# A change to a kernel

A Trainium2 kernel in Tile. Each change is traced through the code before it is run; then its result is given, and at the end why.

## The reference

~~~python
import jax, jax.numpy as jnp
from jax import lax
import numpy as np
D_MODEL = 1024
BATCH = 1
SEQ = 1024
DEPTH = 1
CHUNK = 64
MIX_WIDTH = D_MODEL
CONV_WIDTH = MIX_WIDTH // 2
RET_WIDTH = MIX_WIDTH - CONV_WIDTH
RET_HEADS = 4
RET_HEAD_DIM = RET_WIDTH // RET_HEADS
CONV_KERNEL = 31
D_FF = 4 * D_MODEL
ROPE_BASE = 10000.0
EPS = 1e-6
IN_WIDTH = 2 * CONV_WIDTH + 4 * RET_WIDTH
kernel_name = "hybrid_conv_retention_encoder"
def rms_norm(x, g):
    xf = x.astype(jnp.float32)
    y = xf * lax.rsqrt(jnp.mean(xf * xf, axis=-1, keepdims=True) + EPS)
    return (y * g.astype(jnp.float32)).astype(x.dtype)
def layer_norm(x, g, b):
    xf = x.astype(jnp.float32)
    mu = jnp.mean(xf, axis=-1, keepdims=True)
    var = jnp.mean(jnp.square(xf - mu), axis=-1, keepdims=True)
    y = (xf - mu) * lax.rsqrt(var + EPS)
    return (y * g.astype(jnp.float32) + b.astype(jnp.float32)).astype(x.dtype)
def conv_group(u, w_dw, b_dw, ln_g, ln_b):
    a, gate = jnp.split(u, 2, axis=-1)
    h = a * jax.nn.sigmoid(gate)
    h = lax.conv_general_dilated(
        h, w_dw[:, None, :], window_strides=(1,),
        padding=[(CONV_KERNEL - 1, 0)],
        dimension_numbers=("NWC", "WIO", "NWC"),
        feature_group_count=CONV_WIDTH) + b_dw
    h = layer_norm(h, ln_g, ln_b)
    return jax.nn.silu(h)
def rotary(x, cos, sin):
    x1, x2 = jnp.split(x, 2, axis=-1)
    c = cos[None, :, None, :]
    s = sin[None, :, None, :]
    return jnp.concatenate([x1 * c - x2 * s, x1 * s + x2 * c], axis=-1)
def chunk_retention(q, k, v):
    b, s, h, d = q.shape
    n = s // CHUNK
    dt = q.dtype
    q = q.reshape(b, n, CHUNK, h, d)
    k = k.reshape(b, n, CHUNK, h, d)
    v = v.reshape(b, n, CHUNK, h, d)
    log_gamma = jnp.log(1.0 - jnp.exp2(-5.0 - jnp.arange(h, dtype=jnp.float32)))
    idx = jnp.arange(CHUNK, dtype=jnp.float32)
    dist = jnp.abs(idx[:, None] - idx[None, :])
    d_intra = jnp.exp(log_gamma[:, None, None] * dist[None]).astype(dt)
    w_key = jnp.exp(log_gamma[:, None] * (CHUNK - 1 - idx)[None]).astype(dt)
    w_qry = jnp.exp(log_gamma[:, None] * (idx + 1.0)[None]).astype(dt)
    g_chunk = jnp.exp(log_gamma * CHUNK).astype(dt)[None, :, None, None]
    scores = jnp.einsum("bnihd,bnjhd->bnhij", q, k) * d_intra
    o_intra = jnp.einsum("bnhij,bnjhe->bnihe", scores, v)
    kv = jnp.einsum("bnjhd,hj,bnjhe->nbhde", k, w_key, v)
    def step(state, kv_c):
        return state * g_chunk + kv_c, state
    _, s_prev = lax.scan(step, jnp.zeros((b, h, d, d), dt), kv)
    o_inter = jnp.einsum("bnihd,hi,nbhde->bnihe", q, w_qry, s_prev)
    return (o_intra + o_inter).reshape(b, s, h, d)
def retention_group(q, k, v, g, norm_g, cos, sin):
    b, s, _ = q.shape
    q = rotary(q.reshape(b, s, RET_HEADS, RET_HEAD_DIM), cos, sin)
    k = rotary(k.reshape(b, s, RET_HEADS, RET_HEAD_DIM), cos, sin) * (RET_HEAD_DIM ** -0.5)
    v = v.reshape(b, s, RET_HEADS, RET_HEAD_DIM)
    o = chunk_retention(q, k, v)
    o = rms_norm(o, norm_g.reshape(RET_HEADS, RET_HEAD_DIM))
    return o.reshape(b, s, RET_WIDTH) * jax.nn.silu(g)
def setup_inputs(seed: int = 0) -> dict:
    key = jax.random.key(seed)
    ks = jax.random.split(key, 16)
    f32 = jnp.float32
    nrm = lambda k, shape, scale: jax.random.normal(k, shape, f32) * scale
    return {
        "x": nrm(ks[0], (BATCH, SEQ, D_MODEL), 1.0),
        "norm1_g": 1.0 + nrm(ks[1], (DEPTH, D_MODEL), 0.02),
        "w_in": nrm(ks[2], (DEPTH, D_MODEL, IN_WIDTH), D_MODEL ** -0.5),
        "conv_w": nrm(ks[3], (DEPTH, CONV_KERNEL, CONV_WIDTH), CONV_KERNEL ** -0.5),
        "conv_b": nrm(ks[4], (DEPTH, CONV_WIDTH), 0.02),
        "conv_ln_g": 1.0 + nrm(ks[5], (DEPTH, CONV_WIDTH), 0.02),
        "conv_ln_b": nrm(ks[6], (DEPTH, CONV_WIDTH), 0.02),
        "ret_norm_g": 1.0 + nrm(ks[7], (DEPTH, RET_WIDTH), 0.02),
        "w_out": nrm(ks[8], (DEPTH, MIX_WIDTH, D_MODEL), MIX_WIDTH ** -0.5),
        "norm2_g": 1.0 + nrm(ks[9], (DEPTH, D_MODEL), 0.02),
        "w_ff1": nrm(ks[10], (DEPTH, D_MODEL, D_FF), D_MODEL ** -0.5),
        "w_ff2": nrm(ks[11], (DEPTH, D_FF, D_MODEL), D_FF ** -0.5),
        "final_g": 1.0 + nrm(ks[12], (D_MODEL,), 0.02),
    }
def reference(x, norm1_g, w_in, conv_w, conv_b, conv_ln_g, conv_ln_b, ret_norm_g,
              w_out, norm2_g, w_ff1, w_ff2, final_g):
    s = x.shape[1]
    pos = jnp.arange(s, dtype=jnp.float32)
    inv_freq = ROPE_BASE ** (-jnp.arange(0, RET_HEAD_DIM, 2, dtype=jnp.float32) / RET_HEAD_DIM)
    ang = pos[:, None] * inv_freq[None, :]
    cos = jnp.cos(ang).astype(x.dtype)
    sin = jnp.sin(ang).astype(x.dtype)
    split_at = [2 * CONV_WIDTH + i * RET_WIDTH for i in range(4)]
    for l in range(DEPTH):
        h = rms_norm(x, norm1_g[l])
        u = h @ w_in[l]
        u_conv, q, k, v, g = jnp.split(u, split_at, axis=-1)
        a_out = conv_group(u_conv, conv_w[l], conv_b[l], conv_ln_g[l], conv_ln_b[l])
        b_out = retention_group(q, k, v, g, ret_norm_g[l], cos, sin)
        x = x + jnp.concatenate([a_out, b_out], axis=-1) @ w_out[l]
        h = rms_norm(x, norm2_g[l])
        x = x + jnp.square(jax.nn.relu(h @ w_ff1[l])) @ w_ff2[l]
    return rms_norm(x, final_g)
_first_inputs = setup_inputs
def setup_inputs(seed=0):
    import zlib
    import numpy as np
    out = dict(_first_inputs(seed))
    spreads = {}
    factors = {'norm1_g': 2.859,
     'conv_b': 15.958,
     'conv_ln_g': 46.488,
     'conv_ln_b': 52.475,
     'ret_norm_g': 20.415,
     'norm2_g': 10.484,
     'final_g': 8.263}
    for name, (base, spread) in spreads.items():
        noise = np.random.default_rng([zlib.crc32(name.encode()), seed]).standard_normal(out[name].shape)
        drawn = base * np.exp(spread * noise) if base else spread * noise
        out[name] = __import__('jax').numpy.asarray(drawn.astype(out[name].dtype))
    for name, factor in factors.items():
        out[name] = (out[name] * factor).astype(out[name].dtype)
    return out
_narrow_inputs = setup_inputs
def setup_inputs(seed=0):
    out = dict(_narrow_inputs(seed))
    wider = {'conv_ln_g': 4.18, 'conv_ln_b': 3.82, 'ret_norm_g': 3.73, 'final_g': 3.23}
    for name, times in wider.items():
        mean = out[name].mean()
        out[name] = (mean + times * (out[name] - mean)).astype(out[name].dtype)
    return out
_drawn_inputs = setup_inputs
def setup_inputs(seed=0):
    import zlib
    import numpy as np
    out = dict(_drawn_inputs(seed))
    spreads = {}
    factors = {}
    for name, (base, spread) in spreads.items():
        noise = np.random.default_rng([zlib.crc32(name.encode()), seed]).standard_normal(out[name].shape)
        drawn = base * np.exp(spread * noise) if base else spread * noise
        out[name] = __import__('jax').numpy.asarray(drawn.astype(out[name].dtype))
    for name, factor in factors.items():
        out[name] = (out[name] * factor).astype(out[name].dtype)
    return out
~~~

## The kernel

This version passes the check below.

~~~python
from contextlib import ExitStack, contextmanager
import concourse.bass as bass
import concourse.tile as tile
from concourse import mybir
from concourse.masks import make_identity
from concourse._compat import with_exitstack
F32 = mybir.dt.float32
F32R = mybir.dt.float32r
BF16 = mybir.dt.bfloat16
AF = mybir.ActivationFunctionType
ALU = mybir.AluOpType
PSUM = bass.MemoryType.PSUM
P = 128
D = 1024
S = 1024
CW = 512
H = 4
KT = 31
PAD = KT - 1
CHUNK = 64
FF = 4096
EPS = 1e-6
ND = D // P
NB = S // P
NC = CW // P
NF = FF // P
HALF = 512
GB = 2
NG = NB // GB
@with_exitstack
def hybrid_layer_kernel(
    ctx: ExitStack,
    tc: tile.TileContext,
    x: bass.AP,
    x_cols: bass.AP,
    w_in: bass.AP,
    w_out: bass.AP,
    w1: bass.AP,
    w2: bass.AP,
    vecs: bass.AP,
    final_g: bass.AP,
    trig: bass.AP,
    decay: bass.AP,
    out: bass.AP,
):
    nc = tc.nc
    pool = lambda name, bufs, **kw: ctx.enter_context(tc.tile_pool(name=name, bufs=bufs, **kw))
    const = pool("const", 1)
    blkp = pool("blkp", NB)
    wp = pool("wp", 13)
    rawp = pool("rawp", 2)
    cp = pool("cp", 7)
    sp = pool("sp", 11)
    tiny = pool("tiny", 8)
    ps = pool("ps", 4, space=PSUM)
    pr = pool("pr", 4, space=PSUM)
    @contextmanager
    def background():
        kept = tc.cur_priority
        tc.cur_priority = kept + 1_000_000
        yield
        tc.cur_priority = kept
    ident = const.tile([P, P], F32, name="ident")
    make_identity(nc, ident)
    mhalf = const.tile([P, H], F32, name="mhalf")
    nc.gpsimd.memset(mhalf, -0.5)
    eps1 = const.tile([P, 1], F32, name="eps1")
    nc.gpsimd.memset(eps1, EPS)
    minus1 = const.tile([P, 1], F32, name="minus1")
    nc.gpsimd.memset(minus1, -1.0)
    NV = vecs.shape[1]
    vec = const.tile([P, NV], F32, name="vec")
    o = 0
    cols = {}
    for nm, n in (("n1", ND), ("n2", ND), ("lg", NC), ("lb", NC), ("rg", NC), ("cb", NC), ("cw", NC * KT)):
        cols[nm] = o
        o += n
    col = lambda nm, i: vec[:, cols[nm] + i : cols[nm] + i + 1]
    trg = const.tile([P, 2, NB, 64], F32, name="trg")
    dec = const.tile([P, H * P + 2 * H], F32, name="dec")
    mask = dec[:, 0 : H * P].rearrange("p (h t) -> p h t", h=H)
    vdec = dec[:, H * P : H * P + H]
    oeps = dec[:, H * P + H : H * P + 2 * H]
    gblk = [(1.0 - 2.0 ** (-5 - h)) ** P for h in range(H)]
    ordered = {mybir.EngineType.PE, mybir.EngineType.Activation, mybir.EngineType.DVE}
    def load_raw(src, spare=False):
        if spare:
            raw = cp.tile(list(src.shape), F32, tag="c", name="raw")
        else:
            raw = rawp.tile(list(src.shape), F32, tag="raw", name="raw")
        nc.sync.dma_start(raw, src)
        return raw
    def split(raw, scales, on_dve=False):
        w = wp.tile([P, 2] + list(raw.shape[1:]), F32R, tag="w", name="w")
        if scales is None:
            nc.scalar.activation(w[:, 0], raw, AF.Copy)
            nc.vector.tensor_tensor(w[:, 1], raw, w[:, 0].bitcast(F32), ALU.subtract)
        else:
            for i, s in enumerate(scales):
                if on_dve:
                    nc.vector.tensor_scalar(w[:, 0, i], raw[:, i], s, None, ALU.mult)
                else:
                    nc.scalar.activation(w[:, 0, i], raw[:, i], AF.Copy, scale=s)
                nc.vector.scalar_tensor_tensor(
                    w[:, 1, i], raw[:, i], s, w[:, 0, i].bitcast(F32), ALU.mult, ALU.subtract
                )
        return w
    def load_split(src, scales):
        return split(load_raw(src), scales)
    def mm3(acc, lh, ll, rh, rl, first, last):
        nc.tensor.matmul(acc, lhsT=lh, rhs=rh, start=first, stop=False)
        nc.tensor.matmul(acc, lhsT=lh, rhs=rl, start=False, stop=False)
        nc.tensor.matmul(acc, lhsT=ll, rhs=rh, start=False, stop=last)
    def rstd_of(var, scale, n=1):
        m = tiny.tile([P, H], F32, tag="m", name="m")
        nc.gpsimd.tensor_scalar(m[:, :n], var, scale, EPS, ALU.mult, ALU.add)
        r = tiny.tile([P, H], F32, tag="r", name="r")
        nc.gpsimd.tensor_tensor(r[:, :n], m[:, :n], mhalf[:, :n], ALU.pow)
        return r
    def mean_sq(src):
        tr = sp.tile([P, D], BF16, tag="s", name="trash")
        ss = tiny.tile([P, 1], F32, tag="ss1", name="ss")
        nc.scalar.activation(tr, src, AF.Square, scale=D**-0.5, accum_out=ss)
        return ss
    class Columns:
        def __init__(self):
            self.tiles = {}
        def new(self, h):
            for g in range(2):
                for k in range(2):
                    self.tiles[h, g, k] = wp.tile([P, 4, HALF], F32R, tag="w", name="cols")
        def quad(self, g, k, t):
            return self.tiles[t // 4, g, k][:, :, (t % 4) * P : (t % 4 + 1) * P]
        def block(self, d, k, t):
            return self.quad(d // 4, k, t)[:, d % 4]
        def half(self, d, k, h):
            return self.tiles[h, d // 4, k][:, d % 4]
    def columns_of(src, dst, t):
        if t % 4 == 0:
            dst.new(t // 4)
        for g in range(2):
            pt = pr.tile([P, 4, P], F32, tag="r", name="pt")
            for i in range(4):
                d = 4 * g + i
                nc.tensor.transpose(out=pt[:, i], in_=src[:, d * P : (d + 1) * P], identity=ident)
            split_evac(pt, dst.quad(g, 0, t), dst.quad(g, 1, t))
    def split_evac(src, hi, lo):
        nc.scalar.activation(hi, src, AF.Copy)
        nc.vector.tensor_tensor(lo, src, hi.bitcast(F32), ALU.subtract)
    blk = [blkp.tile([P, 2, CW], F32, tag="blk", name=f"blk{b}") for b in range(NB)]
    flat = lambda b: blk[b].rearrange("p n e -> p (n e)")
    hT = Columns()
    n1_of = lambda i: [col("n1", 2 * i), col("n1", 2 * i + 1)]
    def chunk_w(c):
        return [load_split(w_in[c, i], n1_of(i)) for i in range(ND // 2)]
    def proj_tokens(w, b, acc, d, first, last):
        lh = hT.block(d, 0, b)
        ll = hT.block(d, 1, b)
        mm3(acc, lh, ll, w[d // 2][:, 0, d % 2], w[d // 2][:, 1, d % 2], first, last)
    def bank(i):
        if i % 2:
            return pr.tile([P, HALF], F32, tag="r", name="acc")
        return ps.tile([P, HALF], F32, tag="mm", name="acc")
    def proj_group(w, blocks, i=0):
        accs = [bank(i) for _ in blocks]
        for d in range(ND):
            for a, b in zip(accs, blocks):
                proj_tokens(w, b, a, d, d == 0, d == ND - 1)
        return accs
    r1 = {}
    def evac_v(b, acc):
        nc.vector.scalar_tensor_tensor(
            blk[b][:, 0].rearrange("p (h e) -> p h e", h=H),
            acc.rearrange("p (h e) -> p h e", h=H),
            r1[b],
            vdec.unsqueeze(2).broadcast_to([P, H, P]),
            ALU.mult,
            ALU.mult,
        )
    def load_cols(t, parts=1):
        raw = cp.tile([P, ND, P], F32, tag="c", name="xcol")
        n = ND // parts
        for i in range(parts):
            nc.sync.dma_start(raw[:, i * n : (i + 1) * n], x_cols[t, :, i * n : (i + 1) * n])
        return raw
    def split_cols(raw, t):
        if t % 4 == 0:
            hT.new(t // 4)
        for g in range(2):
            split_evac(raw[:, 4 * g : 4 * g + 4], hT.quad(g, 0, t), hT.quad(g, 1, t))
    def stats(t):
        xt = cp.tile([P, D], F32, tag="c", name="xt")
        nc.sync.dma_start(xt, x[t * P : (t + 1) * P, :])
        r1[t] = const.tile([P, 1], F32, name=f"r1_{t}")
        m = tiny.tile([P, 1], F32, tag="nmr", name="m1")
        nc.gpsimd.tensor_tensor(m, mean_sq(xt), eps1, ALU.add)
        nc.gpsimd.tensor_tensor(r1[t], m, mhalf[:, 0:1], ALU.pow)
    raws = [rawp.tile([P, 2, CW], F32, tag="raw", name="raw")]
    xc = [cp.tile([P, ND, P], F32, tag="c", name="xcol")]
    nc.sync.dma_start(xc[0][:, 0:4], x_cols[0, :, 0:4])
    nc.sync.dma_start(vec, vecs)
    nc.sync.dma_start(raws[0][:, 0], w_in[0, 0][:, 0])
    nc.sync.dma_start(raws[0][:, 1], w_in[0, 0][:, 1])
    nc.sync.dma_start(xc[0][:, 4:8], x_cols[0, :, 4:8])
    raws.append(load_raw(w_in[0, 1]))
    raws += [load_raw(w_in[0, i], spare=True) for i in range(2, 4)]
    xc.append(load_cols(1))
    nc.sync.dma_start(dec, decay)
    with tc.manual_schedule(engines=ordered):
        split_cols(xc[0], 0)
        wv = [split(raws[i], n1_of(i)) for i in range(ND // 2)]
        acc0 = bank(0)
        for d in range(ND):
            proj_tokens(wv, 0, acc0, d, d == 0, d == ND - 1)
        split_cols(xc[1], 1)
    stats(0)
    for t in range(1, 4):
        if t > 1:
            split_cols(xc[t], t)
        xc.append(load_cols(t + 1))
        stats(t)
        acc = bank(0)
        for d in range(ND):
            proj_tokens(wv, t, acc, d, d == 0, d == ND - 1)
        evac_v(t - 1, acc0)
        acc0 = acc
    evac_v(3, acc0)
    for t in range(4, NB):
        if t > 4:
            xc.append(load_cols(t))
        split_cols(xc[t], t)
        stats(t)
    for b, acc in zip(range(4, 8), proj_group(wv, range(4, 8))):
        evac_v(b, acc)
    nc.sync.dma_start(trg, trig)
    ones = const.tile([P, P], F32, name="ones")
    nc.gpsimd.memset(ones, 1.0)
    r1_row = []
    for h in range(2):
        pb = pr.tile([P, 4, P], F32, tag="r", name="pb")
        for i in range(4):
            diag = sp.tile([P, P], F32, tag="s", name="diag")
            nc.gpsimd.tensor_scalar(diag, ident, r1[4 * h + i], None, ALU.mult)
            nc.tensor.matmul(pb[:, i], lhsT=ones, rhs=diag, start=True, stop=True)
        row = sp.tile([P, HALF], F32, tag="s", name="row")
        nc.scalar.activation(row, pb.rearrange("p i t -> p (i t)"), AF.Copy)
        r1_row.append(row)
    glu = []
    wc = [chunk_w(1)]
    for c in range(2):
        w = wc[c]
        for j in range(2):
            if j == 1:
                if c == 0:
                    wc.append(chunk_w(2))
                else:
                    wk = chunk_w(3)
            accs = [bank(j) for _ in range(4)]
            for d in range(ND):
                for q in range(2):
                    lo = (2 * j + q) * P
                    for h in range(2):
                        mm3(
                            accs[2 * q + h],
                            w[d // 2][:, 0, d % 2, lo : lo + P],
                            w[d // 2][:, 1, d % 2, lo : lo + P],
                            hT.half(d, 0, h),
                            hT.half(d, 1, h),
                            d == 0,
                            d == ND - 1,
                        )
            g = cp.tile([P, PAD + S], F32, tag="c", name="glu")
            nc.gpsimd.memset(g[:, 0:PAD], 0.0)
            for h in range(2):
                zg = sp.tile([P, HALF], F32, tag="s", name="zg")
                nc.vector.tensor_tensor(zg, accs[2 + h], r1_row[h], ALU.mult)
                sg = sp.tile([P, HALF], F32, tag="s", name="sg")
                nc.scalar.activation(sg, zg, AF.Sigmoid)
                sr = sp.tile([P, HALF], F32, tag="s", name="sr")
                nc.gpsimd.tensor_tensor(sr, sg, r1_row[h], ALU.mult)
                nc.vector.tensor_tensor(
                    g[:, PAD + h * HALF : PAD + (h + 1) * HALF], accs[h], sr, ALU.mult
                )
            glu.append(g)
    ys = []
    with background():
        for c in range(NC):
            y = cp.tile([P, S], F32, tag="c", name="y")
            tap = lambda k: col("cw", c * KT + k)
            nc.vector.tensor_scalar(y, glu[c][:, 0:S], tap(0), col("cb", c), ALU.mult, ALU.add)
            for k in range(1, KT):
                nc.vector.scalar_tensor_tensor(y, glu[c][:, k : k + S], tap(k), y, ALU.mult, ALU.add)
            ys.append(y)
    def rotary(b, acc, dst):
        a4 = acc.rearrange("p (h k f) -> p h k f", h=H, k=2)
        t1 = sp.tile([P, CW], F32, tag="s", name="t1")
        t2 = sp.tile([P, H, 2, 64], F32, tag="s", name="t2")
        cos = trg[:, 0, b].unsqueeze(1).broadcast_to([P, 2 * H, 64])
        sin = trg[:, 1, b].unsqueeze(1).broadcast_to([P, H, 64])
        nc.vector.scalar_tensor_tensor(
            t1.rearrange("p (k f) -> p k f", f=64), acc.rearrange("p (k f) -> p k f", f=64), r1[b], cos, ALU.mult, ALU.mult
        )
        for k in range(2):
            nc.vector.scalar_tensor_tensor(t2[:, :, k], a4[:, :, 1 - k], r1[b], sin, ALU.mult, ALU.mult)
        t14 = t1.rearrange("p (h k f) -> p h k f", h=H, k=2)
        d4 = dst.rearrange("p (h k f) -> p h k f", h=H, k=2)
        nc.vector.tensor_tensor(d4[:, :, 0], t14[:, :, 0], t2[:, :, 0], ALU.subtract)
        nc.vector.tensor_tensor(d4[:, :, 1], t14[:, :, 1], t2[:, :, 1], ALU.add)
    w = wk
    for g in range(2):
        if g == 1:
            wq = chunk_w(4)
        for b, acc in zip(range(4 * g, 4 * g + 4), proj_group(w, range(4 * g, 4 * g + 4), g)):
            rotary(b, acc, blk[b][:, 1])
    state = [None]
    def rotated(b, acc):
        qr = sp.tile([P, CW], F32, tag="s", name="qr")
        rotary(b, acc, qr)
        return qr
    def retention(b, qr):
        v = blk[b][:, 0].rearrange("p (h e) -> p h e", h=H)
        k = blk[b][:, 1].rearrange("p (h e) -> p h e", h=H)
        pk = pr.tile([P, H, P], F32, tag="r", name="pk")
        for h in range(H):
            nc.tensor.transpose(out=pk[:, h], in_=k[:, h], identity=ident)
        kT = sp.tile([P, H, P], F32, tag="s", name="kT")
        nc.scalar.activation(kT, pk, AF.Copy)
        pq = pr.tile([P, H, P], F32, tag="r", name="pq")
        for h in range(H):
            nc.tensor.transpose(out=pq[:, h], in_=qr[:, h * P : (h + 1) * P], identity=ident)
        qT = sp.tile([P, H, P], F32, tag="s", name="qT")
        nc.scalar.activation(qT, pq, AF.Copy)
        psc = pr.tile([P, H, P], F32, tag="r", name="psc")
        for h in range(H):
            nc.tensor.matmul(psc[:, h], lhsT=kT[:, h], rhs=qT[:, h], start=True, stop=True)
        sT = sp.tile([P, H, P], F32, tag="s", name="sT")
        nc.vector.tensor_tensor(sT, psc, mask, ALU.mult)
        po = pr.tile([P, H, P], F32, tag="r", name="po")
        for h in range(H):
            nc.tensor.matmul(po[:, h], lhsT=sT[:, h], rhs=v[:, h], start=True, stop=state[0] is None)
            if state[0] is not None:
                nc.tensor.matmul(po[:, h], lhsT=qT[:, h], rhs=state[0][:, h], start=False, stop=True)
        if b < NB - 1:
            pkv = pr.tile([P, H, P], F32, tag="r", name="pkv")
            for h in range(H):
                nc.tensor.matmul(pkv[:, h], lhsT=k[:, h], rhs=v[:, h], start=True, stop=True)
            new = sp.tile([P, H, P], F32, tag="s", name="state")
            if state[0] is None:
                nc.scalar.activation(new, pkv, AF.Copy)
            else:
                for h in range(H):
                    nc.vector.scalar_tensor_tensor(
                        new[:, h], state[0][:, h], gblk[h], pkv[:, h], ALU.mult, ALU.add
                    )
            state[0] = new
        ss = tiny.tile([P, H], F32, tag="ss", name="sso")
        tr = sp.tile([P, H, P], BF16, tag="s", name="trash")
        for h in range(H):
            nc.scalar.activation(tr[:, h], po[:, h], AF.Square, scale=P**-0.5, accum_out=ss[:, h : h + 1])
        m = tiny.tile([P, H], F32, tag="m", name="mo")
        nc.gpsimd.tensor_tensor(m, ss, oeps, ALU.add)
        r = tiny.tile([P, H], F32, tag="r", name="ro")
        nc.gpsimd.tensor_tensor(r, m, mhalf, ALU.pow)
        for h in range(H):
            nc.scalar.activation(v[:, h], po[:, h], AF.Copy, scale=r[:, h : h + 1])
    waiting = []
    for g in range(NG):
        if g == NG - 1:
            wg = chunk_w(5)
        blocks = range(GB * g, GB * g + GB)
        accs = proj_group(wq, blocks)
        for b, qr in waiting:
            retention(b, qr)
        waiting = [(b, rotated(b, acc)) for b, acc in zip(blocks, accs)]
    def load_wo(first, scales):
        return [
            load_split(w_out[first + c].unsqueeze(1), [col("rg", c)] if scales else None) for c in range(NC)
        ]
    for g in range(NG):
        if g == NG - 1:
            wo = load_wo(NC, True)
        blocks = range(GB * g, GB * g + GB)
        accs = proj_group(wg, blocks)
        for b, qr in waiting:
            retention(b, qr)
        waiting = []
        for b, acc in zip(blocks, accs):
            sg = sp.tile([P, CW], F32, tag="s", name="sg")
            nc.scalar.activation(sg, acc, AF.Silu, scale=r1[b])
            nc.vector.tensor_tensor(blk[b][:, 0], blk[b][:, 0], sg, ALU.mult)
    def out_proj(wo, mh, ml):
        accs = []
        for n in range(2):
            acc = ps.tile([P, HALF], F32, tag="mm", name="acc")
            for c in range(NC):
                mm3(
                    acc, mh[:, c], ml[:, c],
                    wo[c][:, 0, 0, n * HALF : (n + 1) * HALF],
                    wo[c][:, 1, 0, n * HALF : (n + 1) * HALF],
                    c == 0, c == NC - 1,
                )
            accs.append(acc)
        return accs
    def split_tiles(src):
        mh = sp.tile([P, NC, P], F32R, tag="s", name="mh")
        ml = sp.tile([P, NC, P], F32R, tag="s", name="ml")
        split_evac(src, mh, ml)
        return mh, ml
    def ret_side(b):
        xr = [sp.tile([P, HALF], F32, tag="s", name="xr") for _ in range(2)]
        for n in range(2):
            nc.sync.dma_start(xr[n], x[b * P : (b + 1) * P, n * HALF : (n + 1) * HALF])
        pt = pr.tile([P, NC, P], F32, tag="r", name="pt")
        for c in range(NC):
            nc.tensor.transpose(out=pt[:, c], in_=blk[b][:, 0, c * P : (c + 1) * P], identity=ident)
        return split_tiles(pt), xr
    normed, sides = {}, {}
    def conv_norm(b):
        py = pr.tile([P, NC, P], F32, tag="r", name="py")
        for c in range(NC):
            nc.tensor.transpose(out=py[:, c], in_=ys[c][:, b * P : (b + 1) * P], identity=ident)
        st = tiny.tile([P, 6], F32, tag="st", name="st")
        nc.vector.bn_stats(st, py.rearrange("p c e -> p (c e)"))
        mv = tiny.tile([P, 2], F32, tag="mv", name="mv")
        nc.vector.bn_aggr(mv, st)
        r = rstd_of(mv[:, 1:2], 1.0)
        yn = sp.tile([P, CW], F32, tag="s", name="yn")
        nmr = tiny.tile([P, 1], F32, tag="nmr", name="nmr")
        nc.gpsimd.tensor_scalar(nmr, mv[:, 0:1], r[:, 0:1], -1.0, ALU.mult, ALU.mult)
        nc.scalar.activation(
            yn, py.rearrange("p c e -> p (c e)"), AF.Identity, bias=nmr[:, 0:1], scale=r[:, 0:1]
        )
        normed[b] = yn
    def conv_side(b):
        yn = normed.pop(b)
        pt = pr.tile([P, NC, P], F32, tag="r", name="pt")
        for c in range(NC):
            nc.tensor.transpose(out=pt[:, c], in_=yn[:, c * P : (c + 1) * P], identity=ident)
        a = sp.tile([P, NC, P], F32, tag="s", name="a")
        for c in range(NC):
            nc.scalar.activation(a[:, c], pt[:, c], AF.Silu, bias=col("lb", c), scale=col("lg", c))
        sides[b] = split_tiles(a)
    rsides = {}
    for b in range(2):
        rsides[b] = ret_side(b)
    for b in range(NB):
        if b + 2 < NB:
            rsides[b + 2] = ret_side(b + 2)
        if b == NB - 2:
            woa = load_wo(0, False)
        if b >= NB - 3:
            conv_norm(b - (NB - 3))
        if b >= NB - 2:
            conv_side(b - (NB - 2))
        (mh, ml), xr = rsides.pop(b)
        for n, acc in enumerate(out_proj(wo, mh, ml)):
            nc.vector.tensor_tensor(blk[b][:, n], acc, xr[n], ALU.add)
    h2T = Columns()
    r2 = {}
    for b in range(NB):
        if b + 3 < NB:
            conv_norm(b + 3)
        if b + 2 < NB:
            conv_side(b + 2)
        if b >= 1:
            columns_of(flat(b - 1), h2T, b - 1)
        for n, acc in enumerate(out_proj(woa, *sides.pop(b))):
            nc.vector.tensor_tensor(blk[b][:, n], acc, blk[b][:, n], ALU.add)
        r2[b] = const.tile([P, 1], F32, name=f"r2_{b}")
        m = tiny.tile([P, 1], F32, tag="nmr", name="m2")
        nc.gpsimd.tensor_tensor(m, mean_sq(flat(b)), eps1, ALU.add)
        nc.gpsimd.tensor_tensor(r2[b], m, minus1, ALU.pow)
    hid = {}
    def load_split1(f):
        return split(load_raw(w1[f]), [col("n2", d) for d in range(ND)])
    def ff1_half(f, w, h):
        acc = pr.tile([P, HALF], F32, tag="r", name="acc1")
        for d in range(ND):
            mm3(
                acc, w[:, 0, d], w[:, 1, d],
                h2T.half(d, 0, h),
                h2T.half(d, 1, h),
                d == 0, d == ND - 1,
            )
        rl = sp.tile([P, HALF], F32, tag="s", name="rl")
        nc.scalar.activation(rl, acc, AF.Relu)
        sq = sp.tile([P, HALF], F32, tag="s", name="sq")
        nc.vector.scalar_tensor_tensor(sq, acc, 0.0, rl, ALU.max, ALU.mult)
        hi, lo = hid[f]
        sl = slice(h * HALF, (h + 1) * HALF)
        split_evac(sq, hi[:, sl], lo[:, sl])
    def new_hid(f):
        hid[f] = (
            cp.tile([P, S], F32R, tag="c", name="hid_h"),
            cp.tile([P, S], F32R, tag="c", name="hid_l"),
        )
    def ff1(f):
        w = load_split1(f)
        new_hid(f)
        for h in range(2):
            ff1_half(f, w, h)
    fg = [sp.tile([P, HALF], F32, tag="s", name="fg") for _ in range(2)]
    for n in range(2):
        nc.sync.dma_start(fg[n], final_g[n * HALF : (n + 1) * HALF].partition_broadcast(P))
    def ff2_piece(w, fs, b, lo, hi):
        acc = ps.tile([P, hi - lo], F32, tag="mm", name="acc2")
        for i, f in enumerate(fs):
            h, l = hid[f]
            mm3(
                acc, h[:, b * P : (b + 1) * P], l[:, b * P : (b + 1) * P],
                w[i][:, 0, 0, lo:hi],
                w[i][:, 1, 0, lo:hi],
                i == 0, i == len(fs) - 1,
            )
        xb = flat(b)[:, lo:hi]
        nc.vector.scalar_tensor_tensor(xb, acc, r2[b], xb, ALU.mult, ALU.add)
        return xb
    def w2_of(fs):
        return [load_split(w2[f].unsqueeze(1), None) for f in fs]
    def ff2(fs):
        w = w2_of(fs)
        for b in range(NB):
            for n in range(2):
                ff2_piece(w, fs, b, n * HALF, (n + 1) * HALF)
    def store(b, r, x0=None):
        for n in range(2):
            ot = sp.tile([P, HALF], F32, tag="s", name="ot")
            if n == 0 and x0 is not None:
                nc.scalar.activation(ot, x0, AF.Copy, scale=r)
            else:
                nc.vector.scalar_tensor_tensor(ot, blk[b][:, n], r, fg[n], ALU.mult, ALU.mult)
            nc.sync.dma_start(out[b * P : (b + 1) * P, n * HALF : (n + 1) * HALF], ot)
    def ff2_last(fs):
        w = w2_of(fs)
        rs = []
        for b in range(NB):
            last = b == NB - 1
            cuts = [0, HALF, D - HALF // 2, D] if last else [0, HALF, D]
            var = eps1
            for i, (lo, hi) in enumerate(zip(cuts, cuts[1:])):
                xb = ff2_piece(w, fs, b, lo, hi)
                tr = sp.tile([P, HALF], BF16, tag="s", name="trash")
                ss = tiny.tile([P, 1], F32, tag="ss1", name="ss")
                nc.scalar.activation(tr[:, : hi - lo], xb, AF.Square, scale=D**-0.5, accum_out=ss)
                more = tiny.tile([P, 1], F32, tag="nmr", name="var")
                nc.gpsimd.tensor_tensor(more, var, ss, ALU.add)
                var = more
                if i == 0 and b > 0:
                    store(b - 1, rs[b - 1])
                if last and i == 0:
                    x0 = sp.tile([P, HALF], F32, tag="s", name="x0")
                    nc.gpsimd.tensor_tensor(x0, xb, fg[0], ALU.mult)
            r = tiny.tile([P, 1], F32, tag="r1", name="r")
            nc.gpsimd.tensor_tensor(r, var, mhalf[:, 0:1], ALU.pow)
            rs.append(r)
        store(NB - 1, r, x0)
    ws = [load_split1(f) for f in range(2)]
    for f in range(2):
        new_hid(f)
    for h in range(2):
        for f in range(2):
            ff1_half(f, ws[f], h)
            if h == 0:
                if f == 0:
                    columns_of(flat(NB - 1), h2T, NB - 1)
    cuts = [0] + list(range(3, NF - 3, 2)) + [NF - 3, NF]
    groups = [list(range(a, b)) for a, b in zip(cuts, cuts[1:])]
    for f in groups[0][2:]:
        ff1(f)
    for i, fs in enumerate(groups[:-1]):
        nxt = groups[i + 1]
        if i > 0:
            ff1(nxt[0])
        ff2(fs)
        for f in nxt[i > 0 :]:
            ff1(f)
    ff2_last(groups[-1])
def _constants():
    import numpy as np
    e = -np.arange(0, P, 2, dtype=np.float64) / P
    inv = (10000.0**e).astype(np.float32)
    ang = (np.arange(S, dtype=np.float32)[:, None] * inv[None, :]).astype(np.float32).astype(np.float64)
    trig = np.stack([np.cos(ang), np.sin(ang)]).astype(np.float32)
    trig = trig.reshape(2, NB, P, 64).transpose(2, 0, 1, 3)
    lg = np.log(1.0 - 2.0 ** (-5.0 - np.arange(H)))
    i = np.arange(P, dtype=np.float64)
    s, t = i[:, None], i[None, :]
    d = np.where(s // CHUNK == t // CHUNK, np.abs(t - s), t - s)
    seen = (s // CHUNK) <= (t // CHUNK)
    dec = np.zeros((P, H * P + 2 * H))
    for h in range(H):
        dec[:, h * P : (h + 1) * P] = np.where(seen, np.exp(lg[h] * (d - (P - 1 - s) - (t + 1))), 0.0)
        dec[:, H * P + h] = np.exp(lg[h] * (P - 1 - i))
        dec[:, H * P + H + h] = EPS * P * np.exp(-2.0 * lg[h] * (i + 1))
    return np.ascontiguousarray(trig), dec.astype(np.float32)
def kernel(x, norm1_g, w_in, conv_w, conv_b, conv_ln_g, conv_ln_b, ret_norm_g, w_out, norm2_g, w_ff1, w_ff2, final_g):
    import numpy as np
    import concourse.bacc as bacc
    from concourse.bass_utils import run_bass_kernel_spmd as run
    pcol = lambda v: np.asarray(v).reshape(-1, P).T
    wi = np.asarray(w_in)[0]
    q0 = 2 * CW
    chunks = [wi[:, q0 + 2 * CW : q0 + 3 * CW]]
    for c in range(2):
        for_a = [wi[:, (2 * c + j) * P : (2 * c + j + 1) * P] for j in range(2)]
        for_g = [wi[:, CW + (2 * c + j) * P : CW + (2 * c + j + 1) * P] for j in range(2)]
        chunks.append(np.concatenate([for_a[0], for_g[0], for_a[1], for_g[1]], axis=1))
    chunks += [wi[:, q0 + CW : q0 + 2 * CW], wi[:, q0 : q0 + CW], wi[:, q0 + 3 * CW : q0 + 4 * CW]]
    trig, decay = _constants()
    cw = np.asarray(conv_w)[0].T.reshape(NC, P, KT).transpose(1, 0, 2).reshape(P, NC * KT)
    arrays = {
        "x": np.asarray(x)[0],
        "x_cols": np.asarray(x)[0].reshape(NB, P, ND, P).transpose(0, 3, 2, 1),
        "w_in": np.stack(chunks).reshape(6, ND // 2, 2, P, CW).transpose(0, 1, 3, 2, 4),
        "w_out": np.asarray(w_out)[0].reshape(2 * NC, P, D),
        "w1": np.asarray(w_ff1)[0].reshape(ND, P, NF, P).transpose(2, 1, 0, 3),
        "w2": np.asarray(w_ff2)[0].reshape(NF, P, D),
        "vecs": np.concatenate(
            [pcol(norm1_g), pcol(norm2_g), pcol(conv_ln_g), pcol(conv_ln_b), pcol(ret_norm_g), pcol(conv_b), cw], axis=1
        ),
        "final_g": np.asarray(final_g),
        "trig": trig,
        "decay": decay,
    }
    nc = bacc.Bacc("TRN2", target_bir_lowering=False, num_devices=1)
    ins, args = {}, []
    for name, a in arrays.items():
        a = np.ascontiguousarray(a)
        ins[f"in_{name}_dram"] = a
        args.append(nc.dram_tensor(f"in_{name}_dram", a.shape, mybir.dt.from_np(a.dtype), kind="ExternalInput").ap())
    args.append(nc.dram_tensor("out_0_dram", (S, D), F32, kind="ExternalOutput").ap())
    with tile.TileContext(nc) as tc:
        hybrid_layer_kernel(tc, *args)
    r = run(nc, [ins], core_ids=[0])
    return r.results[0]["out_0_dram"].reshape(1, S, D)
~~~

## The check

Each version is built for the chip and then run in the instruction-level simulator with its race detector on. The run must end, and the outputs must be finite and agree with the reference within bounds. A version can fail by a data race, a semaphore race, a deadlock, NaN or inf, wrong values, a read of memory that it has not written, or a refusal by the build. The simulator fills memory that was never written with NaN and refuses most reads of bytes that still belong to an earlier tile. Tile gives a tile its slot at its first write; tiles of one tag take their slots in the order in which the code first writes them, while other ready work may be reordered; a deadlock over slots is found when the kernel is built.

## Change 1, to the kernel above

~~~diff
--- before.py
+++ after.py
@@ -27,6 +27,7 @@
 HALF = 512
 GB = 2
 NG = NB // GB
+QUOTA = (11, 11, 11, 20, 30, 24, 17)
 @with_exitstack
 def hybrid_layer_kernel(
     ctx: ExitStack,
@@ -77,11 +78,10 @@
         o += n
     col = lambda nm, i: vec[:, cols[nm] + i : cols[nm] + i + 1]
     trg = const.tile([P, 2, NB, 64], F32, name="trg")
-    dec = const.tile([P, H * P + 2 * H], F32, name="dec")
+    dec = const.tile([P, H * P + 2 * NB * H], F32, name="dec")
     mask = dec[:, 0 : H * P].rearrange("p (h t) -> p h t", h=H)
-    vdec = dec[:, H * P : H * P + H]
-    oeps = dec[:, H * P + H : H * P + 2 * H]
-    gblk = [(1.0 - 2.0 ** (-5 - h)) ** P for h in range(H)]
+    vdec = dec[:, H * P : H * P + NB * H].rearrange("p (b h) -> p b h", b=NB)
+    oeps = dec[:, H * P + NB * H :].rearrange("p (b h) -> p b h", b=NB)
     ordered = {mybir.EngineType.PE, mybir.EngineType.Activation, mybir.EngineType.DVE}
     def load_raw(src, spare=False):
         if spare:
@@ -90,27 +90,25 @@
             raw = rawp.tile(list(src.shape), F32, tag="raw", name="raw")
         nc.sync.dma_start(raw, src)
         return raw
-    def split(raw, scales, on_dve=False):
+    def split(raw, scales, rows=False):
         w = wp.tile([P, 2] + list(raw.shape[1:]), F32R, tag="w", name="w")
-        if scales is None:
-            nc.scalar.activation(w[:, 0], raw, AF.Copy)
-            nc.vector.tensor_tensor(w[:, 1], raw, w[:, 0].bitcast(F32), ALU.subtract)
-        else:
-            for i, s in enumerate(scales):
-                if on_dve:
-                    nc.vector.tensor_scalar(w[:, 0, i], raw[:, i], s, None, ALU.mult)
-                else:
-                    nc.scalar.activation(w[:, 0, i], raw[:, i], AF.Copy, scale=s)
+        for i in range(raw.shape[1]) if rows or scales else [slice(None)]:
+            if scales is None:
+                nc.scalar.activation(w[:, 0, i], raw[:, i], AF.Copy)
+                nc.vector.tensor_tensor(w[:, 1, i], raw[:, i], w[:, 0, i].bitcast(F32), ALU.subtract)
+            else:
+                nc.scalar.activation(w[:, 0, i], raw[:, i], AF.Copy, scale=scales[i])
                 nc.vector.scalar_tensor_tensor(
-                    w[:, 1, i], raw[:, i], s, w[:, 0, i].bitcast(F32), ALU.mult, ALU.subtract
+                    w[:, 1, i], raw[:, i], scales[i], w[:, 0, i].bitcast(F32), ALU.mult, ALU.subtract
                 )
         return w
     def load_split(src, scales):
         return split(load_raw(src), scales)
+    pe_log, tap_log = [], []
     def mm3(acc, lh, ll, rh, rl, first, last):
         nc.tensor.matmul(acc, lhsT=lh, rhs=rh, start=first, stop=False)
         nc.tensor.matmul(acc, lhsT=lh, rhs=rl, start=False, stop=False)
-        nc.tensor.matmul(acc, lhsT=ll, rhs=rh, start=False, stop=last)
+        pe_log.append(nc.tensor.matmul(acc, lhsT=ll, rhs=rh, start=False, stop=last))
     def rstd_of(var, scale, n=1):
         m = tiny.tile([P, H], F32, tag="m", name="m")
         nc.gpsimd.tensor_scalar(m[:, :n], var, scale, EPS, ALU.mult, ALU.add)
@@ -150,9 +148,8 @@
     blk = [blkp.tile([P, 2, CW], F32, tag="blk", name=f"blk{b}") for b in range(NB)]
     flat = lambda b: blk[b].rearrange("p n e -> p (n e)")
     hT = Columns()
-    n1_of = lambda i: [col("n1", 2 * i), col("n1", 2 * i + 1)]
     def chunk_w(c):
-        return [load_split(w_in[c, i], n1_of(i)) for i in range(ND // 2)]
+        return [load_split(w_in[c, i], None) for i in range(ND // 2)]
     def proj_tokens(w, b, acc, d, first, last):
         lh = hT.block(d, 0, b)
         ll = hT.block(d, 1, b)
@@ -173,7 +170,7 @@
             blk[b][:, 0].rearrange("p (h e) -> p h e", h=H),
             acc.rearrange("p (h e) -> p h e", h=H),
             r1[b],
-            vdec.unsqueeze(2).broadcast_to([P, H, P]),
+            vdec[:, b].unsqueeze(2).broadcast_to([P, H, P]),
             ALU.mult,
             ALU.mult,
         )
@@ -183,11 +180,13 @@
         for i in range(parts):
             nc.sync.dma_start(raw[:, i * n : (i + 1) * n], x_cols[t, :, i * n : (i + 1) * n])
         return raw
-    def split_cols(raw, t):
-        if t % 4 == 0:
+    def split_cols(raw, t, ds=range(ND)):
+        if t % 4 == 0 and ds[0] == 0:
             hT.new(t // 4)
-        for g in range(2):
-            split_evac(raw[:, 4 * g : 4 * g + 4], hT.quad(g, 0, t), hT.quad(g, 1, t))
+        for d in ds:
+            hi, lo = hT.block(d, 0, t), hT.block(d, 1, t)
+            nc.scalar.activation(hi, raw[:, d], AF.Copy, scale=col("n1", d))
+            nc.vector.scalar_tensor_tensor(lo, raw[:, d], col("n1", d), hi.bitcast(F32), ALU.mult, ALU.subtract)
     def stats(t):
         xt = cp.tile([P, D], F32, tag="c", name="xt")
         nc.sync.dma_start(xt, x[t * P : (t + 1) * P, :])
@@ -197,18 +196,22 @@
         nc.gpsimd.tensor_tensor(r1[t], m, mhalf[:, 0:1], ALU.pow)
     raws = [rawp.tile([P, 2, CW], F32, tag="raw", name="raw")]
     xc = [cp.tile([P, ND, P], F32, tag="c", name="xcol")]
+    nc.sync.dma_start(vec, vecs)
     nc.sync.dma_start(xc[0][:, 0:4], x_cols[0, :, 0:4])
-    nc.sync.dma_start(vec, vecs)
     nc.sync.dma_start(raws[0][:, 0], w_in[0, 0][:, 0])
     nc.sync.dma_start(raws[0][:, 1], w_in[0, 0][:, 1])
+    raws.append(load_raw(w_in[0, 1]))
     nc.sync.dma_start(xc[0][:, 4:8], x_cols[0, :, 4:8])
-    raws.append(load_raw(w_in[0, 1]))
     raws += [load_raw(w_in[0, i], spare=True) for i in range(2, 4)]
     xc.append(load_cols(1))
     nc.sync.dma_start(dec, decay)
     with tc.manual_schedule(engines=ordered):
-        split_cols(xc[0], 0)
-        wv = [split(raws[i], n1_of(i)) for i in range(ND // 2)]
+        warm = tiny.tile([P, 1], F32, tag="ss1", name="warm")
+        nc.scalar.activation(warm, mhalf[:, 0:1], AF.Square)
+        split_cols(xc[0], 0, range(4))
+        wv = [split(raws[i], None, rows=True) for i in range(2)]
+        split_cols(xc[0], 0, range(4, 8))
+        wv += [split(raws[i], None, rows=True) for i in range(2, ND // 2)]
         acc0 = bank(0)
         for d in range(ND):
             proj_tokens(wv, 0, acc0, d, d == 0, d == ND - 1)
@@ -245,7 +248,7 @@
         row = sp.tile([P, HALF], F32, tag="s", name="row")
         nc.scalar.activation(row, pb.rearrange("p i t -> p (i t)"), AF.Copy)
         r1_row.append(row)
-    glu = []
+    glu, marks = [], []
     wc = [chunk_w(1)]
     for c in range(2):
         w = wc[c]
@@ -282,14 +285,17 @@
                     g[:, PAD + h * HALF : PAD + (h + 1) * HALF], accs[h], sr, ALU.mult
                 )
             glu.append(g)
+            marks.append(len(pe_log))
     ys = []
     with background():
         for c in range(NC):
             y = cp.tile([P, S], F32, tag="c", name="y")
             tap = lambda k: col("cw", c * KT + k)
-            nc.vector.tensor_scalar(y, glu[c][:, 0:S], tap(0), col("cb", c), ALU.mult, ALU.add)
+            nc.scalar.activation(y, glu[c][:, 0:S], AF.Identity, bias=col("cb", c), scale=tap(0))
             for k in range(1, KT):
-                nc.vector.scalar_tensor_tensor(y, glu[c][:, k : k + S], tap(k), y, ALU.mult, ALU.add)
+                tap_log.append(
+                    nc.vector.scalar_tensor_tensor(y, glu[c][:, k : k + S], tap(k), y, ALU.mult, ALU.add)
+                )
             ys.append(y)
     def rotary(b, acc, dst):
         a4 = acc.rearrange("p (h k f) -> p h k f", h=H, k=2)
@@ -312,7 +318,9 @@
             wq = chunk_w(4)
         for b, acc in zip(range(4 * g, 4 * g + 4), proj_group(w, range(4 * g, 4 * g + 4), g)):
             rotary(b, acc, blk[b][:, 1])
+    marks.append(len(pe_log))
     state = [None]
+    pstate = pr.tile([P, H, P], F32, tag="r", name="pstate")
     def rotated(b, acc):
         qr = sp.tile([P, CW], F32, tag="s", name="qr")
         rotary(b, acc, qr)
@@ -330,64 +338,56 @@
             nc.tensor.transpose(out=pq[:, h], in_=qr[:, h * P : (h + 1) * P], identity=ident)
         qT = sp.tile([P, H, P], F32, tag="s", name="qT")
         nc.scalar.activation(qT, pq, AF.Copy)
+        old = state[0]
+        if b < NB - 1:
+            for h in range(H):
+                nc.tensor.matmul(
+                    pstate[:, h], lhsT=k[:, h], rhs=v[:, h],
+                    start=b == 0 and h == 0, stop=b == NB - 2, skip_group_check=True,
+                )
+            state[0] = sp.tile([P, H, P], F32, tag="s", name="state")
+            nc.scalar.activation(state[0], pstate, AF.Copy)
+        yield
         psc = pr.tile([P, H, P], F32, tag="r", name="psc")
         for h in range(H):
             nc.tensor.matmul(psc[:, h], lhsT=kT[:, h], rhs=qT[:, h], start=True, stop=True)
         sT = sp.tile([P, H, P], F32, tag="s", name="sT")
         nc.vector.tensor_tensor(sT, psc, mask, ALU.mult)
+        yield
         po = pr.tile([P, H, P], F32, tag="r", name="po")
         for h in range(H):
-            nc.tensor.matmul(po[:, h], lhsT=sT[:, h], rhs=v[:, h], start=True, stop=state[0] is None)
-            if state[0] is not None:
-                nc.tensor.matmul(po[:, h], lhsT=qT[:, h], rhs=state[0][:, h], start=False, stop=True)
-        if b < NB - 1:
-            pkv = pr.tile([P, H, P], F32, tag="r", name="pkv")
-            for h in range(H):
-                nc.tensor.matmul(pkv[:, h], lhsT=k[:, h], rhs=v[:, h], start=True, stop=True)
-            new = sp.tile([P, H, P], F32, tag="s", name="state")
-            if state[0] is None:
-                nc.scalar.activation(new, pkv, AF.Copy)
-            else:
-                for h in range(H):
-                    nc.vector.scalar_tensor_tensor(
-                        new[:, h], state[0][:, h], gblk[h], pkv[:, h], ALU.mult, ALU.add
-                    )
-            state[0] = new
+            nc.tensor.matmul(po[:, h], lhsT=sT[:, h], rhs=v[:, h], start=True, stop=old is None)
+            if old is not None:
+                nc.tensor.matmul(po[:, h], lhsT=qT[:, h], rhs=old[:, h], start=False, stop=True)
         ss = tiny.tile([P, H], F32, tag="ss", name="sso")
         tr = sp.tile([P, H, P], BF16, tag="s", name="trash")
         for h in range(H):
             nc.scalar.activation(tr[:, h], po[:, h], AF.Square, scale=P**-0.5, accum_out=ss[:, h : h + 1])
         m = tiny.tile([P, H], F32, tag="m", name="mo")
-        nc.gpsimd.tensor_tensor(m, ss, oeps, ALU.add)
+        nc.gpsimd.tensor_tensor(m, ss, oeps[:, b], ALU.add)
         r = tiny.tile([P, H], F32, tag="r", name="ro")
         nc.gpsimd.tensor_tensor(r, m, mhalf, ALU.pow)
         for h in range(H):
             nc.scalar.activation(v[:, h], po[:, h], AF.Copy, scale=r[:, h : h + 1])
+        yield
+    def retain(waiting):
+        runs = [retention(b, qr) for b, qr in waiting]
+        for _ in range(3):
+            for run in runs:
+                next(run)
     waiting = []
     for g in range(NG):
         if g == NG - 1:
             wg = chunk_w(5)
         blocks = range(GB * g, GB * g + GB)
         accs = proj_group(wq, blocks)
-        for b, qr in waiting:
-            retention(b, qr)
+        retain(waiting)
         waiting = [(b, rotated(b, acc)) for b, acc in zip(blocks, accs)]
+    marks.append(len(pe_log))
     def load_wo(first, scales):
         return [
             load_split(w_out[first + c].unsqueeze(1), [col("rg", c)] if scales else None) for c in range(NC)
         ]
-    for g in range(NG):
-        if g == NG - 1:
-            wo = load_wo(NC, True)
-        blocks = range(GB * g, GB * g + GB)
-        accs = proj_group(wg, blocks)
-        for b, qr in waiting:
-            retention(b, qr)
-        waiting = []
-        for b, acc in zip(blocks, accs):
-            sg = sp.tile([P, CW], F32, tag="s", name="sg")
-            nc.scalar.activation(sg, acc, AF.Silu, scale=r1[b])
-            nc.vector.tensor_tensor(blk[b][:, 0], blk[b][:, 0], sg, ALU.mult)
     def out_proj(wo, mh, ml):
         accs = []
         for n in range(2):
@@ -414,6 +414,20 @@
         for c in range(NC):
             nc.tensor.transpose(out=pt[:, c], in_=blk[b][:, 0, c * P : (c + 1) * P], identity=ident)
         return split_tiles(pt), xr
+    rsides = {}
+    for g in range(NG):
+        if g == NG - 1:
+            wo = load_wo(NC, True)
+        blocks = range(GB * g, GB * g + GB)
+        accs = proj_group(wg, blocks)
+        retain(waiting)
+        waiting = []
+        for b, acc in zip(blocks, accs):
+            sg = sp.tile([P, CW], F32, tag="s", name="sg")
+            nc.scalar.activation(sg, acc, AF.Silu, scale=r1[b])
+            nc.vector.tensor_tensor(blk[b][:, 0], blk[b][:, 0], sg, ALU.mult)
+            if b in (4, 5):
+                rsides[b - 4] = ret_side(b - 4)
     normed, sides = {}, {}
     def conv_norm(b):
         py = pr.tile([P, NC, P], F32, tag="r", name="py")
@@ -440,9 +454,7 @@
         for c in range(NC):
             nc.scalar.activation(a[:, c], pt[:, c], AF.Silu, bias=col("lb", c), scale=col("lg", c))
         sides[b] = split_tiles(a)
-    rsides = {}
-    for b in range(2):
-        rsides[b] = ret_side(b)
+    marks.append(len(pe_log))
     for b in range(NB):
         if b + 2 < NB:
             rsides[b + 2] = ret_side(b + 2)
@@ -455,6 +467,19 @@
         (mh, ml), xr = rsides.pop(b)
         for n, acc in enumerate(out_proj(wo, mh, ml)):
             nc.vector.tensor_tensor(blk[b][:, n], acc, xr[n], ALU.add)
+    marks.append(len(pe_log))
+    i = 0
+    for (a, b), n in zip(zip(marks, marks[1:]), QUOTA):
+        for j in range(n):
+            if i < len(tap_log):
+                pe = pe_log[min(a + (b - a) * j // n, len(pe_log) - 1)]
+                tc.add_manual_dep(
+                    tap_log[i].ins if hasattr(tap_log[i], "ins") else tap_log[i],
+                    (pe.ins if hasattr(pe, "ins") else pe).name,
+                    mybir.DependencyInfo(mybir.DependencyClass.NoSync, mybir.DependencyReason.DATA),
+                    reason="VectorE's time goes to the matmuls first",
+                )
+            i += 1
     h2T = Columns()
     r2 = {}
     for b in range(NB):
@@ -587,11 +612,12 @@
     s, t = i[:, None], i[None, :]
     d = np.where(s // CHUNK == t // CHUNK, np.abs(t - s), t - s)
     seen = (s // CHUNK) <= (t // CHUNK)
-    dec = np.zeros((P, H * P + 2 * H))
+    dec = np.zeros((P, H * P + 2 * NB * H))
     for h in range(H):
-        dec[:, h * P : (h + 1) * P] = np.where(seen, np.exp(lg[h] * (d - (P - 1 - s) - (t + 1))), 0.0)
-        dec[:, H * P + h] = np.exp(lg[h] * (P - 1 - i))
-        dec[:, H * P + H + h] = EPS * P * np.exp(-2.0 * lg[h] * (i + 1))
+        dec[:, h * P : (h + 1) * P] = np.where(seen, np.exp(lg[h] * (d - (t - s))), 0.0)
+        for b in range(NB):
+            dec[:, H * P + b * H + h] = np.exp(lg[h] * (P - 1 - i - P * b))
+            dec[:, H * P + (NB + b) * H + h] = EPS * P * np.exp(-2.0 * lg[h] * (P * (b - 1) + i + 1))
     return np.ascontiguousarray(trig), dec.astype(np.float32)
 def kernel(x, norm1_g, w_in, conv_w, conv_b, conv_ln_g, conv_ln_b, ret_norm_g, w_out, norm2_g, w_ff1, w_ff2, final_g):
     import numpy as np
~~~

### Trace

1. Hunks in order.
- `QUOTA` is added.
- `dec` grows from 520 to 576 floats, and `vdec` and `oeps` gain a block axis. `gblk` goes.
- `split` loses `on_dve` and gains `rows`. `pe_log` and `tap_log` are added.
- `n1` moves from `w_in` to `split_cols`, which now works per d.
- The DMA order changes. `warm` (tag ss1) is new, and `split_cols` and `split` interleave in the manual schedule.
- Tap 0 moves to ScalarE, and the remaining taps and matmul marks are recorded.
- `pstate` (tag r, one bank) replaces `pkv`. `retention` becomes a generator driven by `retain`.
- The wg loop moves below `ret_side` and makes sides 0 and 1 itself.
- Manual NoSync edges are added from the taps to matmuls.
- `_constants` is rewritten.

2. `dec` space in bytes per partition: blkp 8·4096=32768; wp 13·8192=106496; rawp 8192; cp 7·4224=29568; sp 11·2048=22528; tiny 8 tags·8·32=2048. Const is ident 512, three smalls 96, vec 640, trg 4096, dec 2304, ones 512, r1 and r2 512, in all 8672. The sum is 210272 against about 208 KiB. It fits with about 2,500 bytes left.

3. `split`. With `scales` None and `rows` False the loop runs once with `slice(None)`, which is the old whole-tile form. With `rows=True`, `raw.shape[1]` is 2 for `w_in`. With scales, shape[1] is 8 for w1 and 1 for w_out, equal to `len(scales)`. Every byte of `w` is written.

4. Is the n1 gain still applied exactly once? `chunk_w` passes None, and `split_cols` scales `raw[:, d]` by `col("n1", d)` per partition. Partition p of column d is feature 128d+p, which matches `pcol`. Every projection reads `hT`, and `stats` uses raw x. `lo` is raw·n1 − hi, so the pair sums to x·n1. Applied once.

5. Manual region. `hT.new(0)` runs only when `ds[0] == 0`, so `range(4, 8)` reuses those tiles. First writes of tag w: two cols, wv0, wv1, two cols, wv2, wv3, which is 8; `new(1)` makes 12 of 13. Each ScalarE write precedes the VectorE subtract that reads it, and matmuls come after. `vec` is loaded and tracked. `warm` reads the memset `mhalf` and has no reader, so it blocks nothing. The two halves of `xc[0]` are written by two DMAs before d 0..3 and d 4..7. No cycle appears.

6. Tap 0: `activation(..., AF.Identity, bias=col("cb"), scale=tap(0))` gives g·w0+b, the same value. Both pointer operands are [P,1] in SBUF, and the form is already used in `conv_norm`. Legal.

7. Decay algebra. v carries γ^(127−s−128b), and the mask is γ^(d−(t−s)). The dropped factor is F = γ^(128(b−1)+t+1). Intra: 127−s−128b + d−t+s + 128b−128+t+1 = d. Inter: 127−s_g + t_g−127 = t_g−s_g. The eps term is EPS·P·γ^(−2(128(b−1)+i+1)) = EPS·P/F². The constants store b at `H*P + b*H + h` and `H*P + (NB+b)*H + h`, matching both rearranges.

8. Does the growing weight overflow? For h=0, lg = −0.03175; at b=7 the weight reaches about e^28.4 = 2.2e12. Unscaled o is of order 2e3, so the kept o is about 4e15 and its square about 2e31, well below 3.4e38. `oeps` reaches about 5e20. The power −0.5 yields about 1e-16, a normal number. Old terms are small beside new ones just as true decay requires, so fp32 accumulation loses nothing relative.

9. `pstate` accumulation. `start=b == 0 and h == 0` clears has_written over the whole bank and all four quadrants, since M=128. The Trainium skill on PSUM says later matmuls without first_mm overwrite where the bit is clear: h=1,2,3 of b=0 do so on disjoint columns. For b=1..6 the bits are set, so they add. Could h=1 run before h=0? Likely not: h=0 is earlier in priority and is the tile's first write, and TensorE matmuls complete in program order. The ScalarE copy of `pstate` between groups is a tracked read of the same bank, so PE b+1 waits for it. The mid-group read is allowed by the hardware, and `skip_group_check=True` is given.

10. Generators. There are three yields and three `next` rounds, so no StopIteration. For waiting (b, b+1), stage 1 of b sets `state[0]`, then b+1 takes it as `old`. At b=0 `old` is None, so `stop=True` holds. At b=6 the last state is made, and b=7 reads it as `old`. `v` is overwritten only in stage 3, after its own pstate and po matmuls.

11. Slots of tag r: `pstate` is first written in retention(0) and last read at b=6, leaving three banks. The order pk,pq,pk,pq,psc,psc,po,po frees each through its own copy or multiply, none of which waits for a later r tile. wq and wg projections use `ps`. No blockage.

12. Slots of tag s, middle trip: old state, two new states, two kT, two qT, two sT = 9, plus a trash = 10 of 11; the two qr are released at pq. In the wg loop, sides 0 and 1 hold 8 and `sg` one more. `ret_side(2)` then needs four: its `ml` is the twelfth, and waits for out_proj(0). That work needs ps slots, `wo` and sides already written, and can be scheduled ahead. `blk[0]` and `blk[1]` are gated in g=0, before they are read at b=4 and 5.

13. Manual edges. `marks` has 4+1+1+1+1 = 8 entries, so seven intervals match seven quotas; the sum is 124 for 120 taps. The first ones tie y0's taps to glu1's matmuls, which need no tap. The last interval takes taps 107..119, j up to 12: 64·12//17 = 45, a matmul of out_proj(5). Does that matmul wait for a tap? `conv_norm(0)` stands before it in the code and needs all taps, but out_proj(5) uses sides made at b=3 and ps banks freed by blk adds. It can overtake those transposes, even if `py` already holds an r bank. y3 needs glu0's cp slot, freed by y0's taps. No cycle. The edge direction is not printed; with the tap as the dependent, as the call form and `reason` suggest, the graph is acyclic.

14. Weighing: no fault is found. The riskiest new access is the shared `pstate` bank, closed by `start=b == 0 and h == 0` with disjoint columns and a tracked copy. The residual doubt is the tap edge to out_proj(5) placed behind `conv_norm(0)`, and the direction of the edges. The forecast is a pass.

Verdict before the run: it passes the check (chance of passing: 80 in 100).

### Result

The version passed the check.

## Why change 1 passed

A near version gave wrong values:

~~~text
output 0 (1, 1024, 1024): relative error 3.331e-02 (under 2e-2 is asked for); farthest at (0, 257, 278): -9.041796684265137 for -4.208199977874756
~~~

From that version to this one:

~~~diff
--- before.py
+++ after.py
@@ -343,5 +343,6 @@
             for h in range(H):
                 nc.tensor.matmul(
-                    pstate[:, h], lhsT=k[:, h], rhs=v[:, h], start=b == 0, stop=b == NB - 2, skip_group_check=True
+                    pstate[:, h], lhsT=k[:, h], rhs=v[:, h],
+                    start=b == 0 and h == 0, stop=b == NB - 2, skip_group_check=True,
                 )
             state[0] = sp.tile([P, H, P], F32, tag="s", name="state")
~~~

The easiest place to break is the state kept in one PSUM bank. `pstate` is [P, H, P] in F32, exactly 2 KiB, so four column groups stay open from b=0 to b=6. The line that keeps it right is `start=b == 0 and h == 0`.

The rule comes from the Trainium skill's PSUM page. A first_mm matmul clears the written bits of the whole bank over the quadrants it writes. A later matmul without it overwrites where the bit is clear and adds where it is set. One clear followed by three overwrites on disjoint columns leaves all bits set, so b=1 to 6 add.

The near version had `start=b == 0` for every h. At b=0 each head's start cleared the bits of the heads before it, leaving only h=3 set. At b=1, heads 0, 1 and 2 overwrote, so block 0's sum was lost from the state of those three heads. Block 2, rows 256 to 383, is the first to read the state after b=1. The farthest error, at row 257, fits that, as does a finite result with relative error 3.331e-02. The two versions differ only in this condition.

On a chip. No chip run of this version is shown, and a pass in the simulator leaves that open.

The trace in hindsight. The forecast was right. Step 9 decided it: it named the bank-wide clear, the overwrites of h=1 to 3 at b=0 and the adds afterwards. One number is false. Step 8 says `oeps` "reaches about 5e20"; 1.28e-4·e^56.9 is about 6.5e20, still far inside fp32. The space sum of 210272 bytes, the 8 marks, the quota sum of 124 and matmul index 45 all recount. Step 9's order of h=0 before h=1 rested partly on a guess about the scheduler, step 8's size of o on an estimate, and step 13's edge direction on the call's form. The pass settles for the check that the heads ran in a harmless order and that the manual edges closed no cycle.

To carry over. When several accumulation groups stay open in one PSUM bank and the same quadrants, check that only the first matmul issued there has start set, and that the groups use disjoint columns. With `skip_group_check=True`, a start per group drops earlier groups' partial sums at their next add, with no error raised.
